# A change to a kernel

A Trainium2 kernel in Tile. Each change is traced through the code before it is run; then its result is given, and at the end why.

## The inputs

From the reference program:

~~~python
D_MODEL = 1024
BATCH = 1
SEQ = 2048
DEPTH = 1
D_MIX = 2 * D_MODEL
D_MLSTM = D_MIX // 2
N_MLSTM_HEADS = 4
DV_HEAD = D_MLSTM // N_MLSTM_HEADS
DQK_HEAD = DV_HEAD // 2
D_QK = N_MLSTM_HEADS * DQK_HEAD
D_CONV = D_MIX - D_MLSTM
N_CONV_GROUPS = 16
CONV_WIDTH = 3
CHUNK = 64
EPS = 1e-6
SPLIT_SIZES = (D_QK, D_QK, D_MLSTM, D_MLSTM, D_MLSTM, N_MLSTM_HEADS, N_MLSTM_HEADS,
               D_CONV, D_CONV, D_CONV, D_CONV)
IN_COLS = 2 * D_QK + 3 * D_MLSTM + 2 * N_MLSTM_HEADS + 4 * D_CONV
kernel_name = "hymba_mlstm_shortconv_hybrid"
_drawn_inputs = setup_inputs
def setup_inputs(seed: int = 0) -> dict:
    key = jax.random.key(seed)
    ks = jax.random.split(key, 11)
    x = jax.random.normal(ks[0], (BATCH, SEQ, D_MODEL), jnp.float32)
    norm_pre = 1.0 + 0.02 * jax.random.normal(ks[1], (DEPTH, D_MODEL), jnp.float32)
    norm_post = 1.0 + 0.02 * jax.random.normal(ks[2], (DEPTH, D_MODEL), jnp.float32)
    w_in = jax.random.normal(ks[3], (DEPTH, D_MODEL, IN_COLS), jnp.float32) * (D_MODEL ** -0.5)
    b_igate = 0.1 * jax.random.normal(ks[4], (DEPTH, N_MLSTM_HEADS), jnp.float32)
    b_fgate = (jnp.linspace(3.0, 6.0, N_MLSTM_HEADS, dtype=jnp.float32)[None, :]
               + 0.1 * jax.random.normal(ks[5], (DEPTH, N_MLSTM_HEADS), jnp.float32))
    head_norm = 1.0 + 0.02 * jax.random.normal(ks[6], (DEPTH, D_MLSTM), jnp.float32)
    conv_w = jax.random.normal(ks[7], (DEPTH, CONV_WIDTH, D_CONV), jnp.float32) * (CONV_WIDTH ** -0.5)
    conv_norm = 1.0 + 0.02 * jax.random.normal(ks[8], (DEPTH, D_CONV), jnp.float32)
    w_out = jax.random.normal(ks[9], (DEPTH, D_MIX, D_MODEL), jnp.float32) * (D_MIX ** -0.5)
    return {"x": x, "norm_pre": norm_pre, "norm_post": norm_post, "w_in": w_in,
            "b_igate": b_igate, "b_fgate": b_fgate, "head_norm": head_norm,
            "conv_w": conv_w, "conv_norm": conv_norm, "w_out": w_out}
def setup_inputs(seed=0):
    import zlib
    import numpy as np
    out = dict(_drawn_inputs(seed))
    spreads = {}
    factors = {'norm_post': 11.309, 'b_igate': 64.0, 'head_norm': 34.611, 'conv_norm': 21.082}
    for name, (base, spread) in spreads.items():
        noise = np.random.default_rng([zlib.crc32(name.encode()), seed]).standard_normal(out[name].shape)
        drawn = base * np.exp(spread * noise) if base else spread * noise
        out[name] = __import__('jax').numpy.asarray(drawn.astype(out[name].dtype))
    for name, factor in factors.items():
        out[name] = (out[name] * factor).astype(out[name].dtype)
    return out
~~~

## The kernel

This version passes the check below. Parts that the changes do not touch are left out, as marked.

~~~python
from collections import defaultdict
from contextlib import ExitStack
import concourse.bass as bass
import concourse.tile as tile
from concourse import mybir
from concourse.masks import make_identity
from concourse._compat import with_exitstack
F32 = mybir.dt.float32
F32R = mybir.dt.float32r
AF = mybir.ActivationFunctionType
ALU = mybir.AluOpType
PSUM = bass.MemoryType.PSUM
DRAM = bass.MemoryType.DRAM
P = 128
SEQ = 2048
DM = 1024
KT = DM // P
KH = KT // 2
NH = 4
DV = 256
HT = 1024
Q = 512
NC = HT // P
# ... lines 24 to 26 left out
NPAIR = 32
NG = NC // 2
SCALE = float(P) ** -0.5
NPROD = 7
NSTART = 2 * NPROD
# ... lines 32 to 61 left out
):
# ... lines 63 to 79 left out
    const = ctx.enter_context(tc.tile_pool(name="const", bufs=1))
# ... lines 81 to 94 left out
    hop_scr = dram.tile([NPROD, P, KH, Q], F32, name="hop_scr")
    w_scr = dram.tile([NPAIR, 4, P, Q], F32, name="w_scr")
# ... lines 97 to 104 left out
    nc.gpsimd.affine_select(
        out=cmask, in_=cmask, compare_op=ALU.is_ge, fill=NEG, base=0,
# ... lines 107 to 110 left out
    ones = const.tile([P, P], F32, name="ones")
    nc.vector.memset(ones, 1.0)
    mhalf = const.tile([P, 16], F32, name="mhalf")
    nc.vector.memset(mhalf, -0.5)
    gh = const.tile([P, KT], F32, name="gh")
    gc = const.tile([P, KT], F32, name="gc")
    gp = const.tile([P, KT], F32, name="gp")
    cw = const.tile([P, KT, 3], F32, name="cw")
    gb = const.tile([P, 2], F32, name="gb")
    halo = const.tile([P, KT, 2], F32, name="halo")
# ... lines 121 to 123 left out
    state = [const.tile([P, VW], F32, name=f"state{h}") for h in range(NH)]
    vH = const.tile([P, 2, VW], F32R, name="vH")
    vL = const.tile([P, 2, VW], F32R, name="vL")
    for c in range(2):
        nc.vector.tensor_copy(vH[:, c, DV : DV + 1], ones[:, 0:1])
        nc.vector.tensor_copy(vH[:, c, DV + 1 : VW], zero[:, 0:1])
        nc.vector.tensor_copy(vL[:, c, DV:VW], zero[:, 0:2])
    rs = const.tile([P, NC], F32, name="rs")
    GW = 100
    wgt = const.tile([P, KT, GW], F32R, name="wgt")
    cpool = ctx.enter_context(tc.tile_pool(name="cpool", bufs=1))
    tpool = ctx.enter_context(tc.tile_pool(name="tpool", bufs=10))
    hpool = ctx.enter_context(tc.tile_pool(name="hpool", bufs=1, side="right"))
# ... lines 137 to 143 stand in the diff
    def t5(name, dtype=F32):
        return tpool.tile([P, Q], dtype, tag="t5", name=name)
    def c4(tag, name, shape=None, dtype=F32):
        return cpool.tile(shape or [P, HT], dtype, tag=tag, name=name, bufs=2 if tag == "cv" else 1)
    def hop_tile(j, part, name, dtype=F32R):
        return hpool.tile([P, KH, Q], dtype, tag=f"h{j}{part}", name=name)
    def flat(t):
        return t.rearrange("p a b -> p (a b)")
    def split_h(dH, src):
        nc.scalar.copy(dH, src)
    def split_l(dH, dL, src):
        nc.vector.tensor_tensor(dL, src, dH.bitcast(F32), ALU.subtract)
    def split(dH, dL, src):
        split_h(dH, src)
        split_l(dH, dL, src)
    EVAC, WEIGHT, STORE, OTHER = range(4)
    agenda = defaultdict(list)
    clock = [0]
    seq = [0]
    def on(slot, fn, level=OTHER):
        seq[0] += 1
        agenda[max(slot, clock[0])].append((level, seq[0], fn))
    def later(d, fn, level=OTHER):
        on(clock[0] + d, fn, level)
    def store(dst, src, d=1):
        later(d, lambda: nc.sync.dma_start(dst, src), STORE)
    def run_slot():
        while agenda[clock[0]]:
            agenda[clock[0]].sort(key=lambda e: e[:2])
            agenda[clock[0]].pop(0)[2]()
        clock[0] += 1
        in_order()
    hops = {}
# ... lines 177 to 184 stand in the diff
        t = rawp.tile([P, Q], F32, tag="raw", name="wraw")
        nc.sync.dma_start(t, src)
        wraw[key] = t
    def kept(hf, n):
        return hf == 1 and n > 1
    def sub(out_, a, b):
        nc.vector.tensor_tensor(out_, a, b, ALU.subtract)
    def w_load(i):
        hf, n, j = wseq[i]
        if kept(hf, n):
            load_raw((hf, n, j), wt[n, RAW[j]] if SUM[j] is None else w_scr[n, SUM[j]])
            return
        for q in ((0,), (2,), (3,), (1,), (), (), ())[j]:
            load_raw((hf, n, q), wt[n, q])
    def w_sum(i):
        hf, n, j = key = wseq[i]
        if kept(hf, n):
            wsrc[key] = wraw.pop(key)
# ... lines 203 to 207 left out
        if j == 1:
            t = rawp.tile([P, Q], F32, tag="raw", name="s3")
            sub(t, A[0], A[2])
        elif j == 2:
            nc.vector.tensor_tensor(A[2], A[2], A[3], ALU.add)
# ... lines 213 to 216 left out
        else:
            t = A[1]
            sub(t, A[1], A[0])
            for q in range(4):
                wraw.pop((hf, n, q))
# ... lines 222 to 224 left out
    def w_high(i):
        W = wp.tile([P, 2, KH, P], F32R, tag="w", name="w")
        split_h(flat(W[:, 0]), wsrc[wseq[i]])
        wops[wseq[i]] = (W[:, 0], W[:, 1])
    def w_low(i):
        wH, wL = wops[wseq[i]]
        split_l(flat(wH), flat(wL), wsrc.pop(wseq[i]))
    def plan_weights():
        for i in range(len(wseq)):
            s = NSTART + i
            for d, fn in ((8, w_load), (3, w_low), (4, w_high), (5, w_sum)):
                on(s - d, lambda i=i, fn=fn: fn(i), WEIGHT)
    def mm_prod(bank, W, B, start, stop):
        (wH, wL), (bH, bL) = W, B
        for k in range(KH):
            first = start and k == 0
            kw = {} if start else {"skip_group_check": True}
            nc.tensor.matmul(bank, wH[:, k, :], bH[:, k, :], start=first, stop=False, **kw)
            nc.tensor.matmul(bank, wH[:, k, :], bL[:, k, :], start=False, stop=False, **kw)
            nc.tensor.matmul(bank, wL[:, k, :], bH[:, k, :], start=False, stop=stop and k == KH - 1, **kw)
    S = {}
# ... lines 246 to 303 left out
    def conv_0(j, cu):
# ... lines 305 to 308 left out
        for tap in (1, 2):
            later(tap, lambda tap=tap: nc.vector.scalar_tensor_tensor(
                cv, cu[:, tap : HT + tap], cw[:, j, tap : tap + 1], cv, ALU.mult, ALU.add))
    def take_bb(hf, g, ch, qd, src, psum):
        cv = S["cv", ch]
        if (ch, qd) == (0, 0):
            S["red"] = sm.tile([P, HT // 32], F32, tag="red", name="red", bufs=1)
        def mult():
            nc.vector.tensor_tensor(cv[:, seg(qd)], src, cv[:, seg(qd)], ALU.mult)
            later(1, square)
        def square():
            sq = t5("sq")
            nc.scalar.activation(sq, cv[:, seg(qd)], AF.Square)
            other = S.pop(("sq", qd), None)
            if other is None:
                S["sq", qd] = sq
            else:
                later(1, lambda: group_stat(g, qd, sq, other))
        if psum:
            mult()
        else:
            later(1, mult)
    def group_stat(g, qd, sq, other):
        red = S["red"][:, 16 * qd : 16 * qd + 16]
        nc.vector.tensor_tensor(sq, sq, other, ALU.add)
        nc.vector.transpose(other, sq)
        nc.vector.tensor_reduce(
            red, other.rearrange("p (j b) -> p j b", b=32), mybir.AxisListType.X, ALU.add)
        rstd(red, 1.0 / 64.0)
        later(3, lambda: group_norm(g, qd, red))
    def rstd(t, scale):
        nc.gpsimd.tensor_scalar(t, t, scale, EPS, ALU.mult, ALU.add)
        nc.gpsimd.tensor_tensor(t, t, mhalf[:, 0 : t.shape[-1]], ALU.pow)
    def group_norm(g, qd, red):
        bc = t5("bc")
        nc.vector.transpose(bc, red[:, :, None].broadcast_to([P, Q // 32, 32]))
        for ch in range(2):
            cv = S["cv", ch][:, seg(qd)]
            j = 2 * g + ch
            nc.vector.scalar_tensor_tensor(cv, cv, gc[:, j : j + 1], bc, ALU.mult, ALU.mult)
    def take_zz(hf, g, ch, qd, src, psum):
        def silu():
            sg = sigmoid(src)
            later(1, lambda: gate_zz(hf, g, ch, qd, src, sg))
        if psum:
            silu()
        else:
            later(1, silu)
    def gate_zz(hf, g, ch, qd, src, sg):
        cv = S["cv", ch][:, seg(qd)]
        nc.vector.tensor_tensor(sg, src, sg, ALU.mult)
        nc.vector.tensor_tensor(sg, sg, cv, ALU.mult)
        store(y_scr[hf][2 * g + ch][:, seg(qd)], sg)
# ... lines 362 to 370 stand in the diff
        def evac(j):
            if j == 0:
                bank["Y"] = bank_("uY")
                nc.scalar.copy(bank["Y"], bank["X"])
            elif j == 1:
                sb["p"] = t5("p")
                nc.scalar.copy(sb["p"], bank["D"])
            elif j == 2:
                sb["u"] = t5("u2")
                nc.scalar.copy(sb["u"], bank["Y"])
            elif j == 3:
                take(0, 0, bank["X"], True)
            elif j == 4:
                c = t5("c22")
                nc.vector.tensor_tensor(c, sb["p"], bank["Y"], ALU.add)
                take(1, 1, c)
            elif j == 5:
                c = t5("c21")
                nc.vector.tensor_tensor(c, sb["u"], bank["D"], ALU.add)
# ... lines 390 to 403 stand in the diff
            nc.scalar.copy(wgt[:, :, 64 * w : 64 * w + 4], raw[:, :, 4 * w : 4 * w + 4])
            nc.vector.tensor_tensor(
                wgt[:, :, 64 * w + 32 : 64 * w + 36], raw[:, :, 4 * w : 4 * w + 4],
                wgt[:, :, 64 * w : 64 * w + 4].bitcast(F32), ALU.subtract)
    def gate_proj(terms):
        bank = ps.tile([P, Q], F32, tag="n", name="gate", bufs=2)[:GW]
        todo = [(B, lo, k, o) for B, lo in terms for k in range(KH) for o in range(2)]
        for i, (B, lo, k, o) in enumerate(todo):
            nc.tensor.matmul(
                bank, wgt[:, lo * KH + k, :], B[o][:, k, :], start=i == 0, stop=i == len(todo) - 1)
        return bank
    def gate_take(hf, qd, bank):
        t = t5("graw")[0:GW]
        nc.scalar.copy(t, bank)
        for i in range(4):
            store(graw_scr[hf][i][:, seg(qd)], t[32 * i : 32 * i + NH])
    def plan_gates(hf, s, scaled):
        W32 = HT * NH // P
        wide = lambda a: a.rearrange("h (c q) -> (h c) q", q=W32)
        f, li, e, d, s2, pz = (
            sm.tile([P, W32], F32, tag="g" + n, name="g" + n, bufs=1) for n in ("f", "li", "e", "d", "s2", "p"))
        R = {}
        def load():
            R["raw"] = sm.tile([P, 4, W32], F32, tag="graw", name="graww", bufs=1)
            for i in range(4):
                nc.sync.dma_start(R["raw"][:, i], wide(graw_scr[hf][i]))
            if scaled:
                R["r"] = sm.tile([P, W32], F32, tag="gr", name="gr", bufs=1)
                for h in range(NH):
                    nc.sync.dma_start(R["r"][h * W32 : (h + 1) * W32], r_scr.rearrange("(c q) -> c q", q=W32))
        def combine():
            for w, t in enumerate((li, f)):
                hi, lo = R["raw"][:, 2 * w], R["raw"][:, 2 * w + 1]
                if scaled:
                    nc.vector.tensor_tensor(t, hi, lo, ALU.add)
                    nc.vector.tensor_tensor(t, t, R["r"], ALU.mult)
                    nc.vector.tensor_scalar(t, t, gb[:, w : w + 1], None, ALU.add)
                else:
                    nc.vector.scalar_tensor_tensor(t, hi, gb[:, w : w + 1], lo, ALU.add, ALU.add)
            store(wide(gate_scr[hf][0]), li)
        def decay():
            nc.scalar.activation(e, f, AF.Abs)
            nc.scalar.activation(e, e, AF.Exp, scale=-1.0)
        def log1p_0():
            nc.vector.tensor_scalar(d, e, 2.0, None, ALU.add)
            nc.vector.reciprocal(d, d)
            nc.vector.tensor_tensor(e, e, d, ALU.mult)
            nc.vector.tensor_tensor(s2, e, e, ALU.mult)
            nc.vector.tensor_scalar(pz, s2, 2.0 / 17.0, 2.0 / 15.0, ALU.mult, ALU.add)
        def log1p_1(cs):
            for c in cs:
                nc.vector.tensor_tensor(pz, pz, s2, ALU.mult)
# ... lines 456 to 482 left out
        def rows_4():
            b, m, iw = R["b"], R["m"], R["lf"]
# ... lines 485 to 493 left out
        def rows_5():
            iw, m = R["lf"], R["m"]
            nc.scalar.activation(iw, iw, AF.Exp)
            store(row_scr[hf][1], iw)
            nc.scalar.activation(m, m, AF.Exp, scale=-1.0)
        def cols():
            pt = ps.tile([P, 2, NC, NH], F32, tag="g", name="gcol")
            for i, t in enumerate((R["li"], R["m"])):
# ... lines 502 to 504 left out
        def cols_take():
            col = sm.tile([P, 2, NC, NH], F32, tag="col", name="col", bufs=2)
            nc.vector.tensor_copy(col, R["pt"])
            S["col", hf] = col
# ... lines 509 to 512 left out
        ):
            on(s + d_, fn)
# ... lines 515 to 519 left out
    def plan_group(hf, h, g, s):
        st = {}
        ts = slice(2 * P * g, 2 * P * g + 2 * P)
        C = state[h]
        def load():
            st["qk"] = ml.tile([P, 2, 2, P], F32, tag="qk", name="qk")
            for i in range(2):
                nc.sync.dma_start(flat(st["qk"][:, i]), qk_scr[i][hf][h][:, ts])
            st["kT"] = ml.tile([P, 2, P], F32, tag="kT", name="kT")
            nc.sync.dma_start(st["kT"], kt_scr[hf][h][ts].rearrange("(c p) d -> p c d", p=P))
            st["v"] = ml.tile([P, 2, DV], F32, tag="v", name="vraw")
            nc.sync.dma_start(st["v"], v_scr[hf][h][ts].rearrange("(c p) d -> p c d", p=P))
            for i, key in enumerate(("R", "iw")):
                st[key] = ml.tile([P, 2, P], F32, tag=key, name=key, bufs=1 + i)
                nc.sync.dma_start(flat(st[key]), row_scr[hf][i, h : h + 1, ts].broadcast_to([P, 2 * P]))
        def weights_0():
            split_h(vH[:, :, :DV], st["v"])
            for c in range(2):
                nc.vector.scalar_tensor_tensor(
                    st["R"][:, c, :], st["R"][:, c, :], S["col", hf][:, 0, 2 * g + c, h : h + 1], cmask,
                    ALU.add, ALU.add)
        def weights_1():
            split_l(vH[:, :, :DV], vL[:, :, :DV], st["v"])
            nc.scalar.activation(st["R"], st["R"], AF.Exp)
            st["ss"] = sm.tile([P, 2], F32, tag="hss", name="hss")
        def scores():
            q, k = st["qk"][:, 0], st["qk"][:, 1]
            pt = st["sT"] = ps.tile([P, 2, P], F32, tag="s", name="sT")
# ... lines 548 to 561 stand in the diff
            st[key] = (H, L)
            split_h(H, st["t" + key])
        def low(key):
# ... lines 565 to 571 stand in the diff
            cL = ml.tile([P, VW], F32R, tag="cL", name="cL")
            S["C", h] = (cH, cL)
            split_h(cH, C)
        def state_low():
            split_l(*S["C", h], C)
        def chunk(c):
            vc = (vH[:, c, :], vL[:, c, :])
            of = lambda key: tuple(t[:, c, :] for t in st[key])
            pn = st["n", c] = ps.tile([P, VW], F32, tag="n", name="num", bufs=2)
            mm3(pn, of("p"), vc, True, first(c))
            if not first(c):
                mm3(pn, of("q"), S["C", h], False, True)
            if not last(c):
                pu = st["u", c] = ps.tile([P, VW], F32, tag="n", name="upd", bufs=2)
                mm3(pu, of("k"), vc, True, True)
# ... lines 587 to 590 left out
        def update(c):
            if first(c):
                nc.vector.tensor_copy(C, st["u", c])
            elif not last(c):
                nc.vector.scalar_tensor_tensor(
                    C, C, st["iw"][:, c, P - 1 : P], st["u", c], ALU.mult, ALU.add)
            rd = st["rd", c] = sm.tile([P, 1], F32, tag="rd", name="rd")
            den = st["n", c][:, DV : DV + 1]
            nc.vector.tensor_scalar(rd, den, S["col", hf][:, 1, 2 * g + c, h : h + 1], None, ALU.max)
            nc.vector.scalar_tensor_tensor(rd, den, -1.0, rd, ALU.mult, ALU.max)
            nc.vector.reciprocal(rd, rd)
        def readout(c):
            if not last(c):
                state_high()
            nb = st["num", c] = ml.tile([P, DV], F32, tag="num", name="numsb", bufs=2)
            nc.scalar.activation(nb, st["n", c][:, :DV], AF.Copy, scale=st["rd", c])
            nc.scalar.activation(st["n", c][:, :DV], nb, AF.Square, accum_out=st["ss"][:, c : c + 1])
        def norm():
            for c in range(2):
                nb = st["num", c]
                nc.scalar.activation(nb, nb, AF.Copy, scale=st["ss"][:, c : c + 1])
        def out_():
            hT = ml.tile([P, 2, 8, 32], F32, tag="hT", name="hT")
            for c in range(2):
                nc.vector.transpose(flat(hT[:, c]), st["num", c])
            dst = h_scr[hf][h, 2 * g : 2 * g + 2].rearrange("c e (j a) (i q) -> i a (c e j) q", a=32, q=32)
            for i in range(4):
# ... lines 618 to 624 stand in the diff
        if not last(1):
            todo.append((11, state_low))
        if hf == 1 and g == 0:
            todo += [(2, state_high), (3, state_low)]
        for d, fn in todo:
            on(s + d, fn)
    def norm_stat(i):
        xn = c4("rb", "xn")
        nc.sync.dma_start(xn, x[HT + i * P : HT + (i + 1) * P, :])
        later(3, lambda: nc.scalar.activation(xn, xn, AF.Square, accum_out=rs[:, i : i + 1]))
    def norm_fin():
        rstd(rs, 1.0 / DM)
        def turn():
            pt = ps.tile([NC, P], F32, tag="g", name="rsT")
            nc.tensor.transpose(pt, rs, ident)
            def go():
                rr = sm.tile([NC, P], F32, tag="rsrow", name="rsrow", bufs=1)
                nc.vector.tensor_copy(rr, pt)
                store(rstd_scr, rr)
            later(1, go)
        later(2, turn)
    def norm_bc():
        S["rb"] = c4("rb", "rstdbc")
        nc.sync.dma_start(S["rb"], rstd_scr.rearrange("c t -> (c t)")[None].broadcast_to([P, HT]))
    def hop_load(k):
        S["b", k] = []
        for half in range(2):
            t = c4("cv", "hb")
            nc.sync.dma_start(t, xt[half * KH + k, :, HT:])
            S["b", k].append(t)
    def hop_make(k):
        b1, b2 = S.pop(("b", k))
# ... lines 657 to 660 left out
        def norm(half, t):
            kk = half * KH + k
            nc.vector.scalar_tensor_tensor(t, t, gp[:, kk : kk + 1], S["rb"], ALU.mult, ALU.mult)
        def first():
            norm(0, b1)
            put(0, B0)
        def second():
            norm(1, b2)
            put(3, B2)
            put(6, B3)
        def third():
            tt = c4("cu", "hT12", [P, 2, Q])
# ... lines 673 to 677 left out
        def fourth():
            T[3], T[4] = t5("hT3"), t5("hT4")
# ... lines 680 to 683 left out
        for d, fn in enumerate((first, second, third, fourth)):
            later(d, fn)
    STAGE = ("cv", "cv", "cu", "rb")
    def hop_fill(m):
        j, half = divmod(m, 2)
        t = c4(STAGE[m % 4], "hst", [P, 2, Q])
        ks = slice(2 * half, 2 * half + 2)
        nc.sync.dma_start(t, hop_scr[j][:, ks, :])
        return j, ks, t
    def hop_high(m):
        j, ks, t = S["fill", m]
        if m % 2 == 0:
            S["next", j] = (hop_tile(j, "H", f"hH{j}"), hop_tile(j, "L", f"hL{j}"))
        split_h(S["next", j][0][:, ks], t)
    def hop_low(m):
        j, ks, t = S.pop(("fill", m))
        H, L = S["next", j]
        split_l(H[:, ks], L[:, ks], t)
    def start():
        nc.sync.dma_start(gp, g_pre_t)
        r0 = hop_tile(5, "L", "xs", F32)
        r1 = hop_tile(5, "H", "xs", F32)
        r2 = [c4("cv", "xs", [P, 2, Q]) for _ in range(2)]
        r3 = c4("cu", "xs", [P, 2, Q])
        r3t = [t5("xs") for _ in range(2)]
        rb = c4("rb", "rb0")
        U = {b: (hop_tile(j, "H", f"uH{b}"), hop_tile(j, "L", f"uL{b}"))
             for b, j in ((0, 3), (2, 6), (1, 2), (3, 4))}
        def raw(b, k, n=1):
            if b < 2:
                return (r0, r1)[b][:, k : k + n]
            if b == 2:
                return r2[k // 2][:, k % 2 : k % 2 + n]
            return r3[:, k : k + n] if k < 2 else r3t[k - 2][:, None, :]
        def load(b, k):
            nc.sync.dma_start(raw(b, k)[:, 0], xt[(b // 2) * KH + k, :, seg(b % 2)])
# ... lines 720 to 742 stand in the diff
            nc.vector.reciprocal(rb[:, seg(qd)], rb[:, seg(qd)])
        def norm(b):
            for k in range(KH):
                t = raw(b, k)[:, 0]
                nc.vector.scalar_tensor_tensor(t, t, col(b, k), rb[:, seg(b % 2)], ALU.mult, ALU.mult)
        def parts(*bs):
            return ((0, 2), (2, 1), (3, 1)) if 3 in bs else ((0, 2), (2, 2))
# ... lines 750 to 758 stand in the diff
            if n == 0 and q < 3:
                W = wp.tile([P, 2, KH, P], F32R, tag="w", name="w")
            else:
                W = startw.tile([P, 2, KH, P], F32R, tag=f"w{n}{q}", name="w")
            split(flat(W[:, 0]), flat(W[:, 1]), wraw.pop((0, n, q)))
            A[n, q] = (W[:, 0], W[:, 1])
        def plain_k(bank, n, ch, qd, half, k):
            (wH, wL), (bH, bL) = A[n, 2 * ch + half], U[2 * half + qd]
            first, end = (half, k) == (0, 0), (half, k) == (1, KH - 1)
            nc.tensor.matmul(bank, wH[:, k, :], bH[:, k, :], start=first, stop=False)
            nc.tensor.matmul(bank, wH[:, k, :], bL[:, k, :], start=False, stop=False)
            nc.tensor.matmul(bank, wL[:, k, :], bH[:, k, :], start=False, stop=end)
        def plain(n, ch, qd, between=None):
            bank = bank_("u")
            for half in range(2):
                for k in range(KH):
                    plain_k(bank, n, ch, qd, half, k)
                if half == 0 and between:
                    between()
            return bank
        def plain_take(n, ch, qd, bank):
# ... lines 780 to 786 stand in the diff
        load(0, 1)
        load_raw((0, 0, 2), wt[0, 2])
        load(0, 2)
        load(0, 3)
        load_raw((0, 0, 1), wt[0, 1])
        load(2, 0)
        load_raw((0, 0, 3), wt[0, 3])
        for k in range(1, KH):
            load(2, k)
# ... lines 796 to 801 stand in the diff
        for dst, src in ((gh, g_head), (cw, conv_w), (gc, g_conv)):
            nc.sync.dma_start(dst, src)
# ... lines 804 to 810 stand in the diff
                for ch in range(2):
# ... lines 812 to 882 stand in the diff
    wos, ys = {}, {}
    def wo_raw(e, half, raw=None):
        raw = raw or t5("wor")
        nc.sync.dma_start(raw, wout[e * P : (e + 1) * P, seg(half)])
        return raw
    def wo_split(e, half, w2, raw):
        split(w2[:, 0, seg(half)], w2[:, 1, seg(half)], raw)
        wos[e] = (w2[:, 0], w2[:, 1])
    def load_wo(e, w2):
        for half in range(2):
            wo_split(e, half, w2, wo_raw(e, half))
    def plan_wo(e):
        s = 2 * U - NPROD + 1 + 3 * e // 4
        j, part = divmod(e, 2)
        R = {}
        def load():
            for half in range(2):
                R[half] = wo_raw(e, half, rawp.tile([P, Q], F32, tag="raw", name="wor"))
        def go():
            w2 = hpool.tile([P, 2, DM], F32R, tag=f"h{j}{'HL'[part]}", name="wo")
            for half in range(2):
                wo_split(e, half, w2, R[half])
        on(s - 2, load)
        on(s, go)
    def y_parts(t, tile_):
        hf, tt = divmod(t, NC)
        ts = slice(tt * P, (tt + 1) * P)
        ys[t] = []
        for g in range(2):
            R = {}
            for half in range(2):
                es = slice(4 * half, 4 * half + 4)
                def load(g=g, half=half, es=es, R=R):
                    r = R[half] = tpool.tile([P, 4, P], F32, tag="t5", name="yr")
                    if g == 0:
# ... lines 918 to 921 left out
                        R["g", half] = tpool.tile([P, 4, P], F32, tag="t5", name="gr")
# ... lines 923 to 925 left out
                def go(g=g, half=half, es=es, R=R):
                    if half == 0:
                        R["H"], R["L"] = tile_(f"yH{g}"), tile_(f"yL{g}")
                    r = R[half]
                    if g == 0:
                        nc.vector.tensor_tensor(r, r, R["g", half], ALU.mult)
                    split(R["H"][:, es], R["L"][:, es], r)
                    if half == 1:
                        ys[t].extend((R["H"][:, i, :], R["L"][:, i, :]) for i in range(8))
# ... lines 935 to 944 left out
    U = NPAIR * NPROD
    OZ0 = 24 * NPROD
# ... lines 947 to 949 left out
    startw = sw.enter_context(tc.tile_pool(name="startw", bufs=1))
    start()
    sw.close()
    ml = ph1.enter_context(tc.tile_pool(name="ml", bufs=1, reuse_waits="tile"))
    plan_gates(0, 15, True)
    plan_gates(1, U + 9, False)
    for i in range(NH * NG):
        h, g = divmod(i, NG)
        plan_group(0, h, g, 41 + 11 * i)
        plan_group(1, h, g, U + 34 + int(11.3 * i))
    for i in range(NC):
        on(60 + 10 * i, lambda i=i: norm_stat(i))
    on(150, norm_fin)
    on(OZ0 + 4, norm_bc)
    for k in range(KH):
        on(OZ0 + 10 + 9 * k, lambda k=k: hop_load(k))
        on(OZ0 + 15 + 9 * k, lambda k=k: hop_make(k))
    def plan_fill():
        for m in range(2 * NPROD):
            s = U - 6 + 11 * m // 14
            early = U - 10 if m < 4 else U - 6 + 11 * (m - 4) // 14 + 2
            def load(m=m):
                S["fill", m] = hop_fill(m)
            on(early, load)
            on(s, lambda m=m: hop_high(m))
            on(s + 1, lambda m=m: hop_low(m))
    plan_fill()
    for i, (load, go) in enumerate(y_parts(0, even_tile())):
        on(2 * U - 3 * NPROD + 2 * i, load)
# ... lines 979 to 985 stand in the diff
            return S["next", j]
    hops = Next()
    for n in range(NPAIR):
        pair(1, n)
        if n == 0:
            for qd, terms in enumerate((((0, 0), (3, 1)), ((0, 0), (4, 0), (6, 1)))):
                bank = gate_proj([(hops[j], lo) for j, lo in terms])
                later(0, lambda qd=qd, bank=bank: gate_take(1, qd, bank))
    while any(agenda.values()):
        run_slot()
    in_order()
    ph1.close()
    def pool2(name, **kw):
        return ctx.enter_context(tc.tile_pool(name=name, reuse_waits="tile", **kw))
    op = pool2("op", bufs=2)
    wo = pool2("wo", bufs=2)
    yb = pool2("yb", bufs=1)
    po = pool2("po", bufs=6, space=PSUM)
    def y_odd(t):
        load_y(t, lambda name: yb.tile([P, 8, P], F32R, tag=name, name=name))
    with tc.high_priority(offset=150):
        for e in range(2 * NPROD, NE):
            load_wo(e, wo.tile([P, 2, DM], F32R, tag="wo", name="wo"))
        y_odd(1)
    gpost = op.tile([P, DM], F32, tag="gpost", name="gpost", bufs=1)
    nc.sync.dma_start(gpost, g_post.broadcast_to([P, DM]))
    for t in range(NT):
        if 0 < t < NT - 1:
            (y_odd if t % 2 == 0 else y_even)(t + 1)
        y2 = ys.pop(t)
# ... lines 1016 to 1019 left out
        parts = [slice(c0, c1) for c0, c1 in zip(cuts, cuts[1:])]
        pts = [po.tile([P, 512], F32, tag="po", name="po")[:, : sl.stop - sl.start] for sl in parts]
        order = [(e, i) for e in range(NE) for i in range(len(parts))]
        if last:
            order.sort(key=lambda ei: ei[1])
        for e, i in order:
            w2 = (wos[e][0][:, parts[i]], wos[e][1][:, parts[i]])
            mm3(pts[i], y2[e], w2, e == 0, e == NE - 1)
        ot = op.tile([P, DM], F32, tag="ot", name="ot")
        junk = op.tile([P, DM], F32, tag="junk", name="junk", bufs=1)
        sss = []
        for i, sl in enumerate(parts):
            ss = op.tile([P, 1], F32, tag=f"oss{i}", name="oss")
            nc.scalar.activation(junk[:, sl], pts[i], AF.Square, accum_out=ss)
            nc.vector.tensor_tensor(ot[:, sl], pts[i], gpost[:, sl], ALU.mult)
            sss.append(ss)
            if i:
                nc.vector.tensor_tensor(sss[0], sss[0], ss, ALU.add)
# ... lines 1038 to 1044 left out
def kernel(**inputs):
# ... lines 1046 to 1081 left out
    for name, a in host.items():
        a = np.ascontiguousarray(a)
        arrays[f"in_{name}_dram"] = a
        args.append(nc.dram_tensor(f"in_{name}_dram", a.shape, _mybir.dt.from_np(a.dtype), kind="ExternalInput").ap())
    args.append(nc.dram_tensor("out_0_dram", (SEQ, DM), F32, kind="ExternalOutput").ap())
# ... lines 1087 to 1090 left out
~~~

## The check

Each version is built for the chip and then run in the instruction-level simulator with its race detector on. The run must end, and the outputs must be finite and agree with the reference within bounds. A version can fail by a data race, a semaphore race, a deadlock, NaN or inf, wrong values, a read of memory that it has not written, or a refusal by the build. The simulator fills memory that was never written with NaN and refuses most reads of bytes that still belong to an earlier tile. Tile gives a tile its slot at its first write; tiles of one tag take their slots in the order in which the code first writes them, while other ready work may be reordered; a deadlock over slots is found when the kernel is built.

## Change 1, to the kernel above

~~~diff
--- before.py
+++ after.py
@@ -137,7 +137,7 @@
     ph1 = ExitStack()
     ml = ph1.enter_context(tc.tile_pool(name="ml", bufs=1))
     sm = ph1.enter_context(tc.tile_pool(name="sm", bufs=2))
-    rawp = ph1.enter_context(tc.tile_pool(name="rawp", bufs=8))
+    rawp = ph1.enter_context(tc.tile_pool(name="rawp", bufs=9))
     wp = ph1.enter_context(tc.tile_pool(name="wp", bufs=5))
     pps = ph1.enter_context(tc.tile_pool(name="pps", bufs=4, space=PSUM))
     ps = ph1.enter_context(tc.tile_pool(name="ps", bufs=1, space=PSUM))
@@ -177,8 +177,9 @@
     wops = {}
     wraw = {}
     wsrc = {}
-    wseq = [(hf, n, j) for hf in range(2) for n in range(NPAIR) if (hf, n) not in ((0, 0), (0, 1))
-            for j in range(NPROD)]
+    TWO = [(0, 2 + c, j) for c, j in (
+        (0, 0), (1, 0), (0, 3), (1, 3), (0, 1), (0, 2), (1, 1), (0, 4), (1, 2), (0, 5), (1, 4), (0, 6), (1, 5), (1, 6))]
+    wseq = TWO + [(hf, n, j) for hf in range(2) for n in range(NPAIR) if hf or n > 3 for j in range(NPROD)]
     RAW = (0, None, None, 1, None, 3, None)
     SUM = (None, 2, 1, None, 0, None, 3)
     def load_raw(key, src):
@@ -362,9 +363,9 @@
     TAKE = {"qk": take_qk, "v": take_v, "oz": take_oz, "uc": take_uc, "bb": take_bb, "zz": take_zz}
     def bank_(name):
         return pps.tile([P, Q], F32, tag="pp", name=name)
-    def pair(hf, n):
+    def products(hf, n, d_bank):
         kind, i = PAIRS[n]
-        bank = {"X": bank_("uX"), "D": bank_("uD")}
+        bank = {}
         sb = {}
         def take(ch, qd, src, psum=False):
             TAKE[kind](hf, i, ch, qd, src, psum)
@@ -390,14 +391,23 @@
                 take(1, 0, c)
             else:
                 take(0, 1, bank["Y"], True)
+        def step(j):
+            if j < 2:
+                bank["XD"[j]] = (bank_, d_bank)[j]("u" + "XD"[j])
+            mm_prod(bank["XDYXYDY"[j]], wops.pop((hf, n, j)), hops[j], j < 2, True)
+            later(1, lambda: evac(j), EVAC)
+            run_slot()
+        return step
+    def pair(hf, n):
+        step = products(hf, n, bank_)
         for j in range(NPROD):
-            b = bank["XDYXYDY"[j]]
-            mm_prod(b, wops.pop((hf, n, j)), hops[j], j < 2, True)
-            later(1, lambda j=j: evac(j), EVAC)
-            run_slot()
+            step(j)
+    def two_pairs():
+        steps = {n: products(0, n, lambda name: ps.tile([P, Q], F32, tag="n", name=name, bufs=2)) for n in (2, 3)}
+        for _, n, j in TWO:
+            steps[n](j)
     def gate_weights():
-        raw = sm.tile([P, KT, 8], F32, tag="wgraw", name="wgraw", bufs=1)
-        nc.sync.dma_start(raw, wg)
+        raw = S.pop("wg")
         nc.vector.tensor_copy(
             wgt.rearrange("p k f -> p (k f)"), zero[:, 0:1].broadcast_to([P, KT * GW]))
         for w in range(2):
@@ -548,14 +558,13 @@
             for c in range(2):
                 nc.tensor.matmul(pt[:, c, :], k[:, c, :], q[:, c, :], start=True, stop=True)
             st["tk"], st["tp"] = st["kT"], st["R"]
-            st["tq"] = ml.tile([P, 2, P], F32, tag="tmp", name="tmp")
+            st["tq"] = q
             nc.vector.tensor_tensor(
                 st["kT"], st["kT"], st["R"][:, :, P - 1 : P].broadcast_to([P, 2, P]), ALU.mult)
-            nc.vector.scalar_tensor_tensor(st["tq"], q, SCALE, st["iw"], ALU.mult, ALU.mult)
         def weigh():
             nc.vector.scalar_tensor_tensor(st["R"], st["sT"], SCALE, st["R"], ALU.mult, ALU.mult)
+            nc.vector.scalar_tensor_tensor(st["tq"], st["tq"], SCALE, st["iw"], ALU.mult, ALU.mult)
             high("k")
-            high("q")
         def high(key):
             H = ml.tile([P, 2, P], F32R, tag=key + "H", name=key + "H")
             L = ml.tile([P, 2, P], F32R, tag=key + "L", name=key + "L")
@@ -565,7 +574,10 @@
             split_l(*st[key], st["t" + key])
         def lows():
             high("p")
+            high("q")
             low("k")
+        def more_lows():
+            low("p")
             low("q")
         def state_high():
             cH = ml.tile([P, VW], F32R, tag="cH", name="cH")
@@ -618,7 +630,7 @@
                 store(dst[i], hT[32 * i : 32 * i + 32].rearrange("a c j q -> a (c j) q"))
         todo = [
             (-5, load), (-2, weights_0), (-1, weights_1), (0, scores), (1, weigh), (2, lows),
-            (3, lambda: low("p")), (4, lambda: chunk(0)), (5, lambda: update(0)), (6, lambda: readout(0)),
+            (3, more_lows), (4, lambda: chunk(0)), (5, lambda: update(0)), (6, lambda: readout(0)),
             (7, state_low), (8, lambda: chunk(1)), (9, lambda: update(1)), (10, lambda: readout(1)),
             (11, lambda: rstd(st["ss"], 1.0 / DV)), (13, norm), (14, out_),
         ]
@@ -720,23 +732,24 @@
         def col(b, k):
             kk = (b // 2) * KH + k
             return gp[:, kk : kk + 1]
-        def unscaled(b, k):
+        def u_high(b, k):
+            nc.scalar.activation(U[b][0][:, k], raw(b, k)[:, 0], AF.Copy, scale=col(b, k))
+        def u_low(b, k):
             H, L = U[b][0][:, k], U[b][1][:, k]
-            nc.scalar.activation(H, raw(b, k)[:, 0], AF.Copy, scale=col(b, k))
             nc.vector.scalar_tensor_tensor(
                 L, raw(b, k)[:, 0], col(b, k), H.bitcast(F32), ALU.mult, ALU.subtract)
-        ssq, acc = {}, {}
-        def square(b, k):
-            sq = t5("xsq")
-            nc.scalar.activation(sq, raw(b, k)[:, 0], AF.Square)
-            qd = b % 2
-            if qd not in acc:
-                acc[qd] = sq
-            else:
-                nc.gpsimd.tensor_tensor(acc[qd], acc[qd], sq, ALU.add)
+        ssq, sq = {}, {}
+        def squares(b):
+            sq[b] = hop_tile(b % 2, "HL"[b // 2], "xsq", F32)
+            for k, n in parts(b):
+                nc.scalar.activation(sq[b][:, k : k + n], raw(b, k, n), AF.Square)
+        def total(qd):
+            a, c = sq[qd], sq[2 + qd]
+            for o, i in ((a, c), (a[:, 0:2], a[:, 2:4]), (a[:, 0], a[:, 1])):
+                nc.vector.tensor_tensor(o, o, i, ALU.add)
         def sum_up(qd):
             ssq[qd] = ps.tile([P, Q], F32, tag="g", name="ssq")
-            nc.tensor.matmul(ssq[qd], ones, acc[qd], start=True, stop=True)
+            nc.tensor.matmul(ssq[qd], ones, sq[qd][:, 0], start=True, stop=True)
         def root(qd):
             nc.scalar.activation(rb[:, seg(qd)], ssq[qd], AF.Sqrt, bias=eps, scale=1.0 / DM)
         def inverse(qd):
@@ -750,9 +763,11 @@
         def diff(o, a, b):
             for k, n in parts(o, a, b):
                 sub(raw(o, k, n), raw(a, k, n), raw(b, k, n))
-        def fill(j, b):
-            H, L = hops[j] = hop_tile(j, "H", f"hH{j}"), hop_tile(j, "L", f"hL{j}")
-            for k, n in parts(b):
+        def fill(j, b, which=slice(None)):
+            if j not in hops:
+                hops[j] = hop_tile(j, "H", f"hH{j}"), hop_tile(j, "L", f"hL{j}")
+            H, L = hops[j]
+            for k, n in parts(b)[which]:
                 split(H[:, k : k + n], L[:, k : k + n], raw(b, k, n))
         A = {}
         def weights(n, q):
@@ -780,7 +795,7 @@
             t = t5("u")
             nc.vector.tensor_tensor(t, bank, rb[:, seg(qd)], ALU.mult)
             kind, i = PAIRS[n]
-            slow = NSTART + 2 * ch + qd - clock[0] if kind == "v" else 0
+            slow = NSTART + 8 + 2 * ch + qd - clock[0] if kind == "v" else 0
             later(slow, lambda: TAKE[kind](0, i, ch, qd, t, False))
         load(0, 0)
         load_raw((0, 0, 0), wt[0, 0])
@@ -796,6 +811,8 @@
         for q in range(4):
             load_raw((0, 1, q), wt[1, q])
         nc.sync.dma_start(gb, gate_bias)
+        S["wg"] = sm.tile([P, KT, 8], F32, tag="wgraw", name="wgraw", bufs=1)
+        nc.sync.dma_start(S["wg"], wg)
         for b in (1, 3):
             for k in range(KH):
                 load(b, k)
@@ -804,7 +821,8 @@
         banks = [bank_("u") for _ in range(2)]
         for half in range(2):
             for k in range(KH):
-                unscaled(2 * half, k)
+                u_high(2 * half, k)
+                u_low(2 * half, k)
                 if k == 0:
                     weights(0, half)
                     weights(0, 2 + half)
@@ -812,71 +830,74 @@
                     plain_k(banks[ch], 0, ch, 0, half, k)
         weights(1, 0)
         weights(1, 1)
-        for half in range(2):
-            for k in range(KH):
-                square(2 * half, k)
+        squares(0)
+        squares(2)
+        total(0)
         weights(1, 2)
         weights(1, 3)
+        gate_weights()
         run_slot()
         for b in (1, 3):
             for k in range(KH):
-                unscaled(b, k)
+                u_high(b, k)
+        for k in range(KH):
+            u_low(1, k)
         p1 = [plain(1, 0, 0, lambda: sum_up(0))]
         root(0)
         inverse(0)
-        norm(0)
-        for b in (1, 3):
-            for k in range(KH):
-                square(b, k)
+        for k in range(KH):
+            u_low(3, k)
+        squares(1)
+        squares(3)
+        total(1)
         run_slot()
         p1.append(plain(1, 1, 0))
         for ch in range(2):
             plain_take(0, ch, 0, banks[ch])
-        norm(2)
-        fill(0, 0)
-        gate_weights()
+        norm(0)
         run_slot()
         gate = gate_proj(((U[0], 0), (U[2], 1)))
         sum_up(1)
         gate_take(0, 0, gate)
         root(1)
+        run_slot()
+        p0 = [plain(0, 0, 1)]
         inverse(1)
-        norm(1)
-        run_slot()
-        p0 = [plain(0, 0, 1)]
         nc.sync.dma_start(r_scr.rearrange("(o t) -> o t", o=1), rb[0:1, :])
         for ch in range(2):
             plain_take(1, ch, 0, p1[ch])
+        fill(0, 0)
+        run_slot()
+        p0.append(plain(0, 1, 1))
+        norm(2)
+        fill(3, 2)
+        run_slot()
+        p1 = [plain(1, 0, 1)]
+        norm(1)
+        run_slot()
         norm(3)
         run_slot()
-        p0.append(plain(0, 1, 1))
-        diff(0, 1, 0)
-        diff(1, 3, 1)
-        fill(1, 1)
-        run_slot()
-        p1 = [plain(1, 0, 1)]
-        fill(3, 2)
-        diff(1, 3, 0)
+        p1.append(plain(1, 1, 1))
         for ch in range(2):
             plain_take(0, ch, 1, p0[ch])
-        run_slot()
-        p1.append(plain(1, 1, 1))
+        diff(0, 1, 0)
+        run_slot()
+        diff(1, 3, 1)
+        run_slot()
+        gate = gate_proj(((U[1], 0), (U[3], 1)))
+        gate_take(0, 1, gate)
+        fill(1, 1)
+        run_slot()
+        for ch in range(2):
+            plain_take(1, ch, 1, p1[ch])
+        run_slot()
+        diff(1, 3, 0)
+        run_slot()
         diff(2, 2, 1)
         run_slot()
-        gate = gate_proj(((U[1], 0), (U[3], 1)))
-        run_slot()
-        plain_take(1, 0, 1, p1[0])
-        gate_take(0, 1, gate)
-        fill(2, 1)
-        run_slot()
-        plain_take(1, 1, 1, p1[1])
-        fill(4, 0)
-        run_slot()
-        fill(5, 2)
-        run_slot()
-        fill(6, 3)
-        run_slot()
-        run_slot()
+        for i, (j, b) in enumerate(((2, 1), (4, 0), (5, 2), (6, 3))):
+            on(NSTART + 2 * i, lambda j=j, b=b: fill(j, b, slice(0, 1)))
+            on(NSTART + 2 * i + 1, lambda j=j, b=b: fill(j, b, slice(1, None)))
         assert clock[0] == NSTART
     NE = 16
     NT = SEQ // P
@@ -979,7 +1000,8 @@
         on(2 * U - 3 * NPROD + 2 * i + 3, go)
     for e in range(2 * NPROD):
         plan_wo(e)
-    for n in range(2, NPAIR):
+    two_pairs()
+    for n in range(4, NPAIR):
         pair(0, n)
     class Next(dict):
         def __missing__(self, j):
~~~

### Trace

1. Hunks in order.
   - `rawp` goes from 8 to 9 buffers (+2 KiB a partition).
   - `wseq` starts with `TWO`: pairs 2 and 3 interleaved.
   - `pair` becomes `products`/`step`. `two_pairs` puts D in PSUM tag "n".
   - `gate_weights` pops `S["wg"]`.
   - `st["tq"]` becomes `q` itself, scaled in `weigh`. Tag "tmp" goes (−1 KiB). `high("q")` and `low("q")` move one slot later.
   - `unscaled` splits into `u_high`/`u_low`.
   - Squares go to `hop_tile(b % 2, "HL"[b // 2])`, tags h0H, h0L, h1H, h1L. `total` adds them on VectorE.
   - `fill` takes a part selection.
   - The v takes move 8 slots later.
   - The `wg` DMA moves early, the start is reordered, and four fills go to slots 14 to 21.
   - The main loop calls `two_pairs()` and then pairs 4 on.

2. Does `assert clock[0] == NSTART` hold? The `run_slot()` calls come after: `gate_weights`, `total(1)`, `norm(0)`, `root(1)`, `fill(0, 0)`, `fill(3, 2)`, `norm(1)`, `norm(3)`, `diff(0,1,0)`, `diff(1,3,1)`, `fill(1,1)`, the last takes, `diff(1,3,0)`, `diff(2,2,1)`. That is 14, equal to 2·7.

3. Product order within a pair. Count idx from slot 14. Pair 2 has j=0,3,1,2,4,5,6 at idx 0,2,4,5,7,9,11; pair 3 at 1,3,6,8,10,12,13. `evac` runs in the following slot, after that slot's matmuls.
   - Is X copied to Y before j=3 adds to X? Pair 2 copies at idx 1 and adds at 2; pair 3 copies at 2 and adds at 3. Yes.
   - D: `p` is copied at 5 (7), and j=5 adds at 9 (12).
   - Y: j=2 at 5 (8), `u2` at 6 (9), j=4 at 7 (10), `c22` at 8 (11), j=6 at 11 (13). Every evacuation precedes the next product into its bank.

4. PSUM. Tags: pps 4, "g" 1, "s" 1, "n" 2, so 8 banks. X2, X3, Y2, Y3 fill pps.
   - Start banks: `banks` are taken at slot 2, the first `p1` at 4, `p0` at 8, the second `p1` at 11. All four are free in program order by slot 14. p0's first bank at slot 4 follows the `banks` takes.
   - Pair 4 needs X2's bank (taken at idx 3), X3's (idx 4), then Y2's (idx 12); no cycle.
   - Y is seeded by a ScalarE copy and accumulated with `start=False`. The Trainium skill's PSUM page says such writes leave the written bits alone, so the bits must be set already. Each pps bank took full 512-column start matmuls over 128 partitions, so they are.
   - D starts with `start=first`; j=5 finds its bits set, and the bank is exclusive to D from idx 4 to 10 or 6 to 13.
   - Printed users of "n" are `gate_proj`, whose bank is copied at slot 10, and `chunk`, from slot 45. Neither overlaps. The body of `take_v` is left out, so whether it uses "n" cannot be read.

5. Raw weights with nine slots. Loads are at idx−8.
   - Pair 2: q0, q1, q2, q3 at −8, −6, −4, −3. Pair 3: −7, −5, −2, 0.
   - Pair 2's `s3` is made at −1 and last read by `w_low` at 1. Pair 3's `s3` is made at 1.
   - Peak at idx 0: 8 + 1 = 9. At idx 1, `w_low` of i=4 sorts before `w_sum` of i=6 by sequence number, so it stays at 9. The +1 is needed and enough.
   - Pair 4's q0 loads at idx 6, after q2 of pair 2 was last read at 4.
   - In-place edits: j=1 reads `A[2]` before j=2 alters it. j=6 overwrites `A[1]` at idx 6, after j=3's `w_low` at −1. The j=4 and j=5 arms are left out, but j=4 still follows j=2 by two slots. `wp` is still five deep, one weight a slot.

6. Are hop operands filled before use? hops[0], [3] and [1] are filled at slots 4, 5 and 10. hops[2] is filled at idx 0–1 and used at 5; [4] at 2–3, used at 7; [5] at 4–5, used at 9; [6] at 6–7, used at 11. `parts(b)[which]` with `slice(0,1)` and `slice(1,None)` covers every k, three parts for b=3. Each is written, in program order, before its matmul.

7. Reused hop tags.
   - h0H/h0L hold squares until `sum_up(0)` reads `sq[0][:, 0]`; `fill(0, 0)` comes later. h1 holds squares until `sum_up(1)`; `fill(1, 1)` is later.
   - `fill(3, 2)` replaces U[0], last used by `gate_proj(((U[0], 0), (U[2], 1)))`.
   - `fill(2,1)` and `fill(4,0)` replace U[1] and U[3] after the second `gate_proj`. `fill(6,3)` replaces U[2].
   - `fill(5,2)` takes r0 and r1 after fills 2 and 4 read them.
   
   Ordering is right throughout.

8. Values in the start. `u_low(3, k)` is issued before `norm(3)`. `squares` reads raw data before any `norm`. `total` sums eight blocks: c into a, halves, then two, giving one [128,512] F32 operand against F32 `ones`. `inverse(1)` precedes the `r_scr` DMA, `norm(1)` and the qd=1 takes. The diffs keep old order: raw0 = b1−b0, raw1 = b3−b1, fill 1, raw1 = b3−raw0, raw2 −= raw1. Nothing changes numerically beyond summation order.

9. Gate data: `S["wg"]` is DMA'd before its pop, and `gate_weights` precedes the first `gate_proj`. The second half's stores run at slot 11, and `plan_gates` is called after `start()`, so its load cannot be before 14.

10. Could "t5" run out of its ten buffers? Longer holders are `r3t` (2, now to slot 21) and the v takes (4, if one starting pair is v). At idx 7, `p2`, `u2` and `p3` add three: 9. X takes at idx 3 and 4 may still hold one while storing. From idx 8 `r3t` is gone and v tiles drain one a slot. Were pairs 0 and 1 both v, 8 + 2 would block `p2`; `PAIRS` is left out. A `slow` test on `kind` suggests a mix, but does not prove it. This stays as residual risk.

11. Other longer holds: `r2` and `r3` keep "cv" and "cu" until about slot 21. Printed users include conv work (pair not visible) and hop loads at `OZ0`; `norm_stat` uses "rb" from slot 60. Not seen to collide.

12. In-place q: scores' matmuls read `q` at slot 0; `weigh` scales it at 1, and Tile orders that write after the reads. `high("q")` is at 2, `low("q")` at 3, `chunk(0)` at 4. The next group loads tag "qk" at this group's slot 6 or later, after the last read. `iw` is only read, and all operands are SBUF.

13. Space: +2 KiB −1 KiB; the total cannot be formed from the printed lines.

14. Weighing: no printed line gives a certain fault. Riskiest is the ninth raw tile at idx 1, closed by `w_low` of i=4 sorting before `w_sum` of i=6. Next are slots in "t5" and "n" through unseen takes, where a fault would be a deadlock. The forecast is a pass.

Verdict before the run: it passes the check (chance of passing: 79 in 100).

### Result

The version passed the check. It also gave the right result on a Trainium2 chip.

## Why change 1 passed

A near version deadlocked:

~~~text
DeadlockException: Deadlock detected!
Tile wraw_684 (needed by I-685, InstDMACopy from kernel.py::187) is waiting for a slot of tag 'raw' of pool 'rawp' (bufs=8); all of that tag's slots are held by s3_648, wraw_539, wraw_545, wraw_578, wraw_583, wraw_616, wraw_629, wraw_641.
If the tiles on a line above must be live at the same time, raise bufs= for their tag or give some of them another tag.
  line 1107, in kernel: with _tile.TileContext(nc) as tc:
~~~

From that version to this one:

~~~diff
--- before.py
+++ after.py
@@ -138,5 +138,5 @@
     ml = ph1.enter_context(tc.tile_pool(name="ml", bufs=1))
     sm = ph1.enter_context(tc.tile_pool(name="sm", bufs=2))
-    rawp = ph1.enter_context(tc.tile_pool(name="rawp", bufs=8))
+    rawp = ph1.enter_context(tc.tile_pool(name="rawp", bufs=9))
     wp = ph1.enter_context(tc.tile_pool(name="wp", bufs=5))
     pps = ph1.enter_context(tc.tile_pool(name="pps", bufs=4, space=PSUM))
@@ -559,12 +559,11 @@
                 nc.tensor.matmul(pt[:, c, :], k[:, c, :], q[:, c, :], start=True, stop=True)
             st["tk"], st["tp"] = st["kT"], st["R"]
-            st["tq"] = ml.tile([P, 2, P], F32, tag="tmp", name="tmp")
+            st["tq"] = q
             nc.vector.tensor_tensor(
                 st["kT"], st["kT"], st["R"][:, :, P - 1 : P].broadcast_to([P, 2, P]), ALU.mult)
-            nc.vector.scalar_tensor_tensor(st["tq"], q, SCALE, st["iw"], ALU.mult, ALU.mult)
         def weigh():
             nc.vector.scalar_tensor_tensor(st["R"], st["sT"], SCALE, st["R"], ALU.mult, ALU.mult)
+            nc.vector.scalar_tensor_tensor(st["tq"], st["tq"], SCALE, st["iw"], ALU.mult, ALU.mult)
             high("k")
-            high("q")
         def high(key):
             H = ml.tile([P, 2, P], F32R, tag=key + "H", name=key + "H")
@@ -576,5 +575,8 @@
         def lows():
             high("p")
+            high("q")
             low("k")
+        def more_lows():
+            low("p")
             low("q")
         def state_high():
@@ -629,5 +631,5 @@
         todo = [
             (-5, load), (-2, weights_0), (-1, weights_1), (0, scores), (1, weigh), (2, lows),
-            (3, lambda: low("p")), (4, lambda: chunk(0)), (5, lambda: update(0)), (6, lambda: readout(0)),
+            (3, more_lows), (4, lambda: chunk(0)), (5, lambda: update(0)), (6, lambda: readout(0)),
             (7, state_low), (8, lambda: chunk(1)), (9, lambda: update(1)), (10, lambda: readout(1)),
             (11, lambda: rstd(st["ss"], 1.0 / DV)), (13, norm), (14, out_),
~~~

The tightest place is tag `raw` as pairs 2 and 3 interleave. Counting slots from `NSTART`, with loads eight slots before use, pair 2's four tiles arrive at −8, −6, −4, −3 and pair 3's at −7, −5, −2, 0. `t = rawp.tile([P, Q], F32, tag="raw", name="s3")` adds one at −1. So eight are held when pair 3's last load comes at slot 0, making nine.

The near version had `bufs=8`. Its message lists seven `wraw` tiles and `s3_648` as holders, with `wraw_684` waiting: the same eight and the ninth, likely pair 3's q3. `s3` is not freed before `w_low` at slot 1, one slot after that load. The message does not print the edge that closes the cycle; `in_order()`, called at each slot's end but not printed, is likely what keeps the store of `s3` to `w_scr`, also at slot 0 and on `nc.sync`, behind that load.

`bufs=9` supplies the missing slot. Nine also suffices at slot 1: `w_low` of the first `s3` sorts before the `w_sum` that makes the second. The rule comes from the message and the code: tiles of a tag live together in code order may not exceed `bufs` where a use that must end before a slot is freed has to come behind the waiting load.

The trace in hindsight. The forecast was right. Step 5 decided it: its "8 + 1 = 9" at idx 0 agrees with the eight holders and one waiter in the message, and "needed and enough" is borne out. Step 5's last read of pair 2's q2 rests on the left-out j=4 arm; step 10's `t5` count rests on left-out `PAIRS`, and steps 4 and 11 on unseen take bodies. The pass settles those slot doubts for the build, and the chip's right result agrees; neither shows the hidden lines. Step 14 put the riskiest point at idx 1, while the near version stopped at the idx 0 load; the same nine-tile count covers both.

To carry over. When two product sequences sharing one tile tag are interleaved, list each tile's first write and last read by slot and compare the peak with `bufs`, including temporaries such as `s3` and the order within a slot.
